# A change to a kernel

A Trainium2 kernel in Tile for eight cores. Each change is traced through the code before it is run; then its result is given, and at the end why.

## The inputs

From the reference program:

~~~python
D_MODEL = 1024
BATCH = 1
SEQ = 256
DEPTH = 1
HEAD_DIM = 64
N_GROUPS = 4
GROUP_WIDTH = D_MODEL // N_GROUPS
H_FOX = GROUP_WIDTH // HEAD_DIM
H_DIFF = GROUP_WIDTH // HEAD_DIM
DIFF_QK_DIM = HEAD_DIM // 2
H_DSA = GROUP_WIDTH // HEAD_DIM
H_IDX = 4
D_IDX = 64
K_SEL_MAX = 256
CONV_CH = GROUP_WIDTH
CONV_WIDTH = 31
Q_BLOCK = 128
NUM_BUCKETS = 32
MAX_DISTANCE = 128
N_BIAS_HEADS = H_DIFF + H_DSA
N_EXPERTS = 32
TOP_K = 4
D_FF = D_MODEL
SWIGLU_LIMIT = 7.0
SWIGLU_ALPHA = 1.702
FORGET_BIAS_INIT = 4.0
DEEPNORM_ALPHA = (2 * DEPTH) ** 0.25
DEEPNORM_BETA = (8 * DEPTH) ** -0.25
LN_EPS = 1e-5
IN_WIDTHS = (GROUP_WIDTH, GROUP_WIDTH, GROUP_WIDTH, H_FOX,
             GROUP_WIDTH, GROUP_WIDTH, GROUP_WIDTH,
             GROUP_WIDTH, GROUP_WIDTH, GROUP_WIDTH, H_IDX * D_IDX, D_IDX, H_IDX,
             2 * CONV_CH)
N_IN = sum(IN_WIDTHS)
SPLIT_POINTS = tuple(sum(IN_WIDTHS[:i + 1]) for i in range(len(IN_WIDTHS) - 1))
V_SLOTS = (2, 6, 9)
F_SLOT = 3
~~~

The reference program's inputs, by name, type and shape, before any split over the cores:

~~~text
x: bfloat16 [1, 256, 1024]
rel_bias: bfloat16 [32, 8]
w_in: bfloat16 [1, 1024, 3144]
forget_b: bfloat16 [1, 4]
diff_lambda: bfloat16 [1, 4, 32]
diff_norm_g: bfloat16 [1, 64]
conv_w: bfloat16 [1, 31, 256]
conv_b: bfloat16 [1, 256]
conv_ln_g: bfloat16 [1, 256]
conv_ln_b: bfloat16 [1, 256]
w_out: bfloat16 [1, 1024, 1024]
ln1_g: bfloat16 [1, 1024]
ln1_b: bfloat16 [1, 1024]
router_w: bfloat16 [1, 1024, 32]
router_b: bfloat16 [1, 32]
w_gu: bfloat16 [1, 32, 1024, 2048]
b_gu: bfloat16 [1, 32, 2048]
w_down: bfloat16 [1, 32, 1024, 1024]
b_down: bfloat16 [1, 32, 1024]
ln2_g: bfloat16 [1, 1024]
ln2_b: bfloat16 [1, 1024]
~~~

## The kernel

This version passes the check below. Parts that the changes do not touch are left out, as marked.

~~~python
import math
import ml_dtypes
import numpy as np
import concourse.bass as bass
import concourse.tile as tile
from concourse import mybir
BF = mybir.dt.bfloat16
F32 = mybir.dt.float32
ALU = mybir.AluOpType
ACT = mybir.ActivationFunctionType
AX = mybir.AxisListType
GROUPS = [list(range(8))]
ALPHA = 2.0 ** 0.25
EPS = 1e-5
NEG = -1e30
CAP = 64
NBF = ml_dtypes.bfloat16
FQ, FK, FV, FF = 0, 256, 512, 768
DQ, DK, DV = 772, 1028, 1284
SQ, SK, SV = 1540, 1796, 2052
# ... lines 21 to 40 left out
    ident = np.eye(128, dtype=np.float32)
    oh = np.zeros((2, 32, 512), np.float32)
    mask = np.zeros((2, 128, 256), np.float32)
# ... lines 44 to 48 left out
        oh[b, bk[ok], j[ok]] = 1.0
        oh[b, 0, j[~ok]] = 1.0
        mask[b] = NEG * (np.arange(256)[None, :] > 128 * b + 127 - np.arange(128)[:, None])
# ... lines 52 to 60 left out
def kernel(tc: tile.TileContext, ins: dict, outs: list) -> None:
# ... lines 62 to 74 left out
    t_own = nc.inline_tensor(own_np.reshape(8, 128, 64).astype(NBF), name="t_own")
    t_mask = nc.inline_tensor(mask_np.astype(NBF), name="t_mask")
    bias_dram = nc.dram_tensor("bias_rows", [2, 512], BF)
    pid = nc.partition_id()
# ... lines 79 to 82 left out
    def rsqrt(o, i, bias):
        nc.scalar.activation(out=o, in_=i, func=ACT.Ln, bias=bias)
        nc.scalar.activation(out=o, in_=o, func=ACT.Exp, scale=-0.5)
    EN = mybir.EngineType
    with tc.sbuf_pool(name="const", bufs=1) as cp, tc.sbuf_pool(name="wts", bufs=9) as wp, \
            tc.manual_schedule(engines={EN.PE, EN.DVE, EN.Activation, EN.Pool}):
        with tc.sbuf_pool(name="front", bufs=1) as fp:
            xs = fp.tile([128, 2, 1024], BF, name="xs")
# ... lines 91 to 94 left out
            ident, flip, i4 = ct[:, 0:128], ct[:, 128:256], ct[:, 256:288]
# ... lines 96 to 98 left out
            w_in = ins["w_in"][0].rearrange("(k p) c -> p k c", p=128)
            wi = fp.tile([128, 8, 324], BF, name="wi")
            nc.sync.dma_start(out=wi[:], in_=w_in[:, :, IQ:IQ + 324])
            oh = fp.tile([32, 512], BF, name="oh")
            nc.gpsimd.dma_start(out=oh[:], in_=t_oh[bass.ds(blk, 1), :, :].rearrange("o r c -> (o r) c"))
            rel = fp.tile([32, 2], BF, name="rel")
            nc.gpsimd.dma_start(out=rel[:].unsqueeze(2), in_=ins["rel_bias"].rearrange("b (t h) -> b t h", t=2)[:, :, bass.ds(h, 1)])
            mask = fp.tile([128, 256], BF, name="mask")
            nc.gpsimd.dma_start(out=mask[:], in_=t_mask[bass.ds(blk, 1), :, :].rearrange("o r c -> (o r) c"))
            wc = fp.tile([128, 8, 64], BF, name="wc")
# ... lines 109 to 115 stand in the diff
            nc.vector.memset(cwr[:], 0.0)
            nc.gpsimd.dma_start(out=cwr[0:31, :], in_=ins["conv_w"][0])
            cb = fp.tile([1, 32], BF, name="cb")
            nc.gpsimd.dma_start(out=cb[:], in_=ins["conv_b"][0:1, :])
            wf = fp.tile([128, 8, 1], BF, name="wf")
# ... lines 121 to 138 stand in the diff
                wd_t.append(wp.tile([128, 2, 1024], BF, name="wd", bufs=8))
            issued = []
            def sync_dep(i, on):
                tc.add_manual_dep(i.ins, on.ins.name, mybir.DependencyInfo(mybir.DependencyClass.Sync, mybir.DependencyReason.DATA), reason="weights queue")
            def load_weights(n, after=None):
                for _ in range(n):
                    j = len(issued)
                    e, part = j // 3, j % 3
                    if part < 2:
                        src = ins["w_gu"][0, e].rearrange("(k p) c -> p k c", p=128)[:, 4 * part:4 * part + 4, :]
                        dm = nc.sync.dma_start(out=wg_t[e][:, 4 * part:4 * part + 4, :], in_=src)
                    else:
                        dm = nc.sync.dma_start(out=wd_t[e][:], in_=ins["w_down"][0, e].rearrange("(k p) c -> p k c", p=128))
                    if j >= 2:
                        sync_dep(dm, issued[j - 2])
                    elif after is not None:
                        sync_dep(dm, after)
                    issued.append(dm)
            ones = cp.tile([128, 128], BF, name="ones")
            nc.vector.memset(ones[:], 1.0)
            eps = cp.tile([128, 1], F32, name="eps")
            nc.vector.memset(eps[:], EPS)
            epsd = cp.tile([128, 1], F32, name="epsd")
            nc.vector.memset(epsd[:], 64 * EPS)
            c40 = cp.tile([128, 1], F32, name="c40")
            nc.vector.memset(c40[:], 40.0)
            onesf = fp.tile([128, 128], F32, name="onesf")
# ... lines 166 to 171 stand in the diff
            nc.vector.memset(lgs[:], 3e38)
            bgu = cp.tile([128, 512], BF, name="bgu")
            nc.vector.memset(bgu[:], 0.0)
            xh = cp.tile([128, 2, 1024], BF, name="xh")
            with tc.psum_pool(name="pf", bufs=1) as pf:
                def ps(tag, shape, dt=F32, bufs=2):
                    return pf.tile(shape, dt, tag=tag, name=tag, bufs=bufs)
                xT = fp.tile([128, 8, 256], BF, name="xT")
                for k in range(0, 8, 2):
                    tp = ps("big", [128, 2, 2, 128], BF)
# ... lines 182 to 186 left out
                xq = fp.tile([128, 8, 128], BF, name="xq")
                nc.vector.tensor_copy(out=xq[:, :, ::-1], in_=xT[:, :, bass.ds(blk * 128, 128)])
                def proj(w, mov, m, n):
                    p = ps("pj", [m, n])
                    for k in range(8):
                        nc.tensor.matmul(p[:], w(k), mov(k), start=k == 0, stop=k == 7)
                    return p
                ikT = fp.tile([128, 256], BF, name="ikT")
                p = ps("pj", [128, 256])
                for j in range(2):
# ... lines 197 to 202 stand in the diff
                    nc.scalar.copy(out=iqT[:, i, :], in_=p[:])
# ... lines 204 to 211 stand in the diff
                    for hh in (i, i + 2):
# ... lines 213 to 241 stand in the diff
                m8 = fp.tile([128, 8], F32, name="m8")
                def top8():
                    nc.vector.max(out=m8[:], in_=sco[:])
                    nc.vector.match_replace(out=sco[:], in_to_replace=m8[:], in_values=sco[:], imm_value=-3e38)
                p = proj(lambda k: wc[:, k, :], lambda k: xT[:, k, :], 64, 256)
                th = fp.tile([32, 256], F32, name="th")
                def sigmoid(o, i, c):
                    nc.scalar.activation(out=o, in_=i, func=ACT.Relu, bias=c)
                    nc.scalar.activation(out=o, in_=o, func=ACT.Exp, scale=-1.0, bias=c)
                    nc.scalar.activation(out=o, in_=o, func=ACT.Ln, bias=1.0)
                    nc.scalar.activation(out=o, in_=o, func=ACT.Exp, scale=-1.0)
                cwp = ps("sm", [32, 32], BF)
                nc.tensor.transpose(cwp[:], cwr[:], ident[0:32, 0:32])
                sigmoid(th[:], p[32:64, :], c40[0:32, :])
                top8()
                top8()
                for j in range(4):
                    g0 = 1 if j == 3 else 0
                    r0 = 2 - j + 4 * g0
                    nc.scalar.copy(out=cwt[32 * j:32 * j + 32, g0:8], in_=cwp[:, r0:31:4])
                nc.vector.tensor_tensor(out=h4[0:32, 28:284], in0=p[0:32, :], in1=th[:], op=ALU.mult)
                cl = fp.tile([128, 8, 32], BF, name="cl")
                nc.gpsimd.tensor_tensor(out=cl[:], in0=i4.unsqueeze(1).to_broadcast([128, 8, 32]),
# ... lines 265 to 273 stand in the diff
                nc.scalar.copy(out=kT[:], in_=p[:])
# ... lines 275 to 288 stand in the diff
                nc.scalar.activation(out=ab[:], in_=ff[:], func=ACT.Abs)
                nc.scalar.activation(out=ab[:], in_=ab[:], func=ACT.Exp, scale=-1.0)
                nc.scalar.activation(out=ab[:], in_=ab[:], func=ACT.Ln, bias=1.0)
                sp = fp.tile([128, 2], F32, name="sp")
                nc.scalar.activation(out=sp[:], in_=ff[:], func=ACT.Relu, scale=-1.0)
# ... lines 294 to 346 stand in the diff
                csend = fp.tile([64, 4, 2, 16], BF, name="csend")
                nm = fp.tile([128, 4], F32, name="nm")
                sm = fp.tile([128, 4], F32, name="sm")
                rc = fp.tile([128, 4], F32, name="rc")
                pr = fp.tile([128, 4, 256], BF, name="pr")
                def rowmax(i, s):
                    nc.vector.tensor_reduce(out=nm[:, i:i + 1], in_=s, axis=AX.X, op=ALU.max, negate=True)
                def expo(i, s):
                    nc.scalar.activation(out=pr[:, i, :], in_=s, func=ACT.Exp, bias=nm[:, i:i + 1], accum_out=sm[:, i:i + 1])
                def pv(i, vi, name):
                    tp = ps("sm", [128, 2, 128], BF)
                    for u in range(2):
                        nc.tensor.transpose(tp[:, u, :], pr[:, i, u * 128:(u + 1) * 128], flip)
                    pT = fp.tile([128, 2, 128], BF, name=name + "T")
                    nc.scalar.copy(out=pT[:], in_=tp[:])
                    y = ps("pj", [64, 128])
# ... lines 363 to 435 stand in the diff
                with tc.collective(replica_groups=GROUPS, shared_outs=[yall[:], ycall[:]], sems=2) as cc:
                    cc.remote_dma_broadcast_einops(yall[:], send[:], remote_sem=cc.sems[0], repeat="R p f -> S p R f")
# ... lines 438 to 477 stand in the diff
                nc.vector.tensor_tensor(out=zv[:, :, 0:1], in0=zt[:, :, 1:2], in1=zv[:, :, 0:1], op=ALU.subtract)
# ... lines 479 to 490 stand in the diff
                    nc.vector.scalar_tensor_tensor(out=lgs[:, w, 0:32], in0=lsum[:, w, :], scalar=zv[:, w, 0:1], in1=lt[:, w, :], op0=ALU.mult, op1=ALU.add)
                t8 = fp.tile([128, 2, 8], F32, name="t8")
                nv = fp.tile([128, 2], F32, name="nv")
                mk = fp.tile([128, 2, 36], F32, name="mk")
                ex = fp.tile([128, 2, 32], F32, name="ex")
# ... lines 496 to 498 left out
                nc.vector.tensor_scalar(out=nv[:].unsqueeze(2), in0=t8[:, :, 0:1], scalar1=-1.0, scalar2=None, op0=ALU.mult)
# ... lines 500 to 506 left out
                pps = ps("sm", [128, 3, 16])
# ... lines 508 to 526 left out
        with tc.psum_pool(name="pm", bufs=1) as pm, tc.sbuf_pool(name="moe", bufs=3) as mp, tc.sbuf_pool(name="late", bufs=1) as lp:
# ... lines 528 to 533 left out
            def onehot(S, SG, es, p):
                n = es.stop - es.start
                for u in range(2):
                    nc.vector.tensor_tensor(out=S[:, u, :, :], in0=posm[:, u, es].unsqueeze(2).to_broadcast([128, n, CAP]),
                                            in1=slot[:, CAP * p:CAP * p + CAP].unsqueeze(1).to_broadcast([128, n, CAP]), op=ALU.is_equal)
                    nc.gpsimd.tensor_tensor(out=SG[:, u, :, :], in0=S[:, u, :, :], in1=gh[:, u, es].unsqueeze(2).to_broadcast([128, n, CAP]), op=ALU.mult)
            def gather(S, xg, n, ks=range(8)):
                per = 512 // n
                for k in range(ks.start, ks.stop, per):
                    gp = pm.tile([128, per, n], F32, tag="g", name="gp", bufs=3)
                    for kk in range(per):
                        for u in range(2):
# ... lines 546 to 552 stand in the diff
            def first(j, xg, x0):
                gu = pm.tile([128, 2, 4, CAP], F32, tag="gu", name="gu", bufs=1)
                for i in range(2):
                    e = 2 * j + i
                    for q in range(4):
                        t, mt = q // 2, q % 2
                        cols = slice(256 * mt + t, 256 * mt + 256, 2)
                        nc.tensor.matmul(gu[:, i, q, :], bgu[:, cols], ident[:, e:e + 1].to_broadcast([128, CAP]), start=True, stop=False)
# ... lines 561 to 563 left out
            def swiglu(gu, x=""):
# ... lines 565 to 568 left out
                th = mp.tile([128, 2, 2, CAP], F32, name="th" + x, bufs=nb)
                nc.scalar.activation(out=th[:], in_=g[:], func=ACT.Tanh, scale=0.851)
                up = mp.tile([128, 2, 2, CAP], F32, name="up" + x, bufs=nb)
# ... lines 572 to 594 left out
            def more(e, p):
                with tc.If(nmax[e] > p):
# ... lines 597 to 602 left out
                    gather(Sx[:].unsqueeze(2), xgx, 128)
                    gu = pm.tile([128, 512], F32, tag="gu", name="gu", bufs=1)
                    nc.tensor.matmul(gu[:], ident[:, e:e + 1].to_broadcast([128, 128]), bgu[:], start=True, stop=False)
                    for k in range(8):
                        nc.tensor.matmul(gu[:], xgx[:, k, 0, :], wg_t[e][:, k, :], start=False, stop=k == 7)
                    gps = pm.tile([128, 2, 128], BF, tag="g", name="gps", bufs=3)
                    for u in range(2):
                        nc.tensor.transpose(gps[:, u, :], SGx[:, u, :], ident)
                    G = mp.tile([128, 2, 128], BF, name="Gx", bufs=1)
# ... lines 612 to 630 stand in the diff
                        for c in range(2):
                            nc.tensor.matmul(yps[c][:], hT[:, f, :], wd_t[e][:, f, c * 512:(c + 1) * 512], start=f == 0, stop=f == 1)
                    for c in range(2):
                        (nc.scalar.copy, nc.vector.tensor_copy)[c](out=ysb[:, c * 512:(c + 1) * 512], in_=yps[c][:])
# ... lines 635 to 638 left out
            def select(q):
                S_t.append(mp.tile([128, 2, 4, CAP], BF, name="S", bufs=2))
                SG_t.append(mp.tile([128, 2, 4, CAP], BF, name="SG"))
                onehot(S_t[q], SG_t[q], slice(4 * q, 4 * q + 4), 0)
                xg_t.append(mp.tile([128, 8, 4, CAP], BF, name="xg", bufs=2))
# ... lines 644 to 700 left out
            with tc.collective(replica_groups=GROUPS, shared_outs=[got[:]], sems=1) as cc:
                cc.remote_dma_broadcast_einops(got[:], part[:], remote_sem=cc.sems[0], rearrange="R (S a) w f -> S (R a) w f")
                cc.wait_inc(cc.sems[0], 16, acquire=[got[:]])
            zf = pm.tile([128, 256], F32, tag="gu", name="zf", bufs=1)
# ... lines 705 to 728 left out
            with tc.collective(replica_groups=GROUPS, shared_outs=[fall[:]], sems=1) as cc:
                cc.remote_dma_broadcast_einops(fall[:], fin[:], remote_sem=cc.sems[0], repeat="R p f -> S p R f")
                cc.wait_inc(cc.sems[0], 16, acquire=[fall[:]])
# ... lines 732 to 736 left out
~~~

## The check

Each version is built for the chip and then run in the instruction-level simulator with its race detector on. The run must end, and the outputs must be finite and agree with the reference within bounds. A version can fail by a data race, a semaphore race, a deadlock, NaN or inf, wrong values, a read of memory that it has not written, or a refusal by the build. The simulator fills memory that was never written with NaN and refuses most reads of bytes that still belong to an earlier tile. Tile gives a tile its slot at its first write; tiles of one tag take their slots in the order in which the code first writes them, while other ready work may be reordered; a deadlock over slots is found when the kernel is built.

## Change 1, to the kernel above

~~~diff
--- before.py
+++ after.py
@@ -109,7 +109,7 @@
             nc.sync.dma_start(out=wc[:, :, 0:32], in_=w_in[:, :, bass.ds(CU + pid * 32, 32)])
             nc.sync.dma_start(out=wc[:, :, 32:64], in_=w_in[:, :, bass.ds(CU + 256 + pid * 32, 32)])
             wh = fp.tile([128, 8, 9, 64], BF, name="wh")
-            slots = [(2, FK), (3, SK), (0, FQ), (1, SQ), (4, FV), (5, SV), (6, DV), (8, DK), (7, DQ)]
+            slots = [(2, FK), (3, SK), (0, FQ), (1, SQ), (8, DK), (7, DQ), (4, FV), (5, SV), (6, DV)]
             for n, (i, base) in enumerate(slots):
                 nc.sync.dma_start(out=wh[:, :, i, :], in_=w_in[:, :, bass.ds(base + h * 64, 64)])
             cwr = fp.tile([32, 32], BF, name="cwr")
@@ -121,18 +121,6 @@
             nc.gpsimd.dma_start(out=wf[:], in_=w_in[:, :, bass.ds(FF + h, 1)])
             fb = fp.tile([128, 1], F32, name="fb")
             nc.gpsimd.dma_start(out=fb[:], in_=ins["forget_b"][0:1, 0:1].to_broadcast([128, 1]))
-            dl = fp.tile([128, 4, 32], BF, name="dl")
-            nc.sync.dma_start(out=dl[:], in_=ins["diff_lambda"][0:1, :, :].to_broadcast([128, 4, 32]))
-            prow = fp.tile([32, 128], BF, name="prow")
-            nc.vector.memset(prow[:], 0.0)
-            for src, r0, n, w in (("conv_ln_g", 16, 4, 64), ("conv_ln_b", 20, 4, 64), ("diff_norm_g", 24, 1, 64), ("ln1_g", 0, 8, 128), ("ln1_b", 8, 8, 128)):
-                nc.sync.dma_start(out=prow[r0:r0 + n, 0:w], in_=ins[src][0].rearrange("(r c) -> r c", c=w))
-            rw = fp.tile([128, 8, 32], BF, name="rw")
-            nc.sync.dma_start(out=rw[:], in_=ins["router_w"][0].rearrange("(k p) e -> p k e", p=128))
-            rb = fp.tile([1, 32], BF, name="rb")
-            nc.sync.dma_start(out=rb[:], in_=ins["router_b"][:, :])
-            wo = fp.tile([64, 16, 128], BF, name="wo")
-            nc.sync.dma_start(out=wo[:], in_=ins["w_out"][0].rearrange("(s p) c -> p s c", p=64))
             wg_t, wd_t = [], []
             for e in range(16):
                 wg_t.append(wp.tile([128, 8, 512], BF, name="wg"))
@@ -166,6 +154,8 @@
             nc.vector.memset(onesf[:], 1.0)
             cwt = fp.tile([128, 8], BF, name="cwt")
             nc.vector.memset(cwt[:], 0.0)
+            prow = fp.tile([32, 128], BF, name="prow")
+            nc.vector.memset(prow[:], 0.0)
             h4 = fp.tile([128, 28 + 256 + 4], BF, name="h4")
             nc.vector.memset(h4[:], 0.0)
             lgs = fp.tile([128, 2, 36], F32, name="lgs")
@@ -197,6 +187,18 @@
                     for k in range(8):
                         nc.tensor.matmul(p[64 * j:64 * j + 64, :], wi[:, k, 256:320], xT[:, k, :], start=k == 0, stop=k == 7)
                 nc.vector.tensor_copy(out=ikT[:], in_=p[:])
+                bps = ps("sm", [2, 512])
+                nc.tensor.matmul(bps[:], rel[:], oh[:], start=True, stop=True)
+                brow = fp.tile([2, 512], BF, name="brow")
+                nc.scalar.copy(out=brow[:], in_=bps[:])
+                bwr = nc.scalar.dma_start(out=bias_dram[:, :], in_=brow[:])
+                bias = []
+                for i in range(2):
+                    t = fp.tile([128, 256], BF, name=f"bias{i}")
+                    bld = nc.sync.dma_start(out=t[:], in_=bass.AP(bias_dram, i * 512, [[1, 128], [1, 256]]))
+                    bias.append(t)
+                def later(dm):
+                    sync_dep(dm, bwr)
                 iqT = fp.tile([128, 2, 128], BF, name="iqT")
                 for i in range(2):
                     p = proj(lambda k: wi[:, k, i * 128:(i + 1) * 128], lambda k: xq[:, k, :], 128, 128)
@@ -204,8 +206,6 @@
                 iw = fp.tile([128, 4], F32, name="iw")
                 p = proj(lambda k: xq[:, k, :], lambda k: wi[:, k, 320:324], 128, 4)
                 nc.vector.tensor_copy(out=iw[:], in_=p[:])
-                bps = ps("sm", [2, 512])
-                nc.tensor.matmul(bps[:], rel[:], oh[:], start=True, stop=True)
                 sc_ps = [ps("big", [128, 2, 256]) for _ in range(2)]
                 rel_s = fp.tile([128, 4, 256], F32, name="rel_s")
                 for i in range(2):
@@ -213,29 +213,30 @@
                         r = 64 * i
                         nc.tensor.matmul(sc_ps[i][:, hh // 2, :], iqT[r:r + 64, hh // 2, :], ikT[r:r + 64, :], start=True, stop=True)
                     nc.scalar.activation(out=rel_s[:, 2 * i:2 * i + 2, :], in_=sc_ps[i][:], func=ACT.Relu)
-                brow = fp.tile([2, 512], BF, name="brow")
-                nc.scalar.copy(out=brow[:], in_=bps[:])
-                nc.sync.dma_start(out=bias_dram[:, :], in_=brow[:])
-                bias = []
-                for i in range(2):
-                    t = fp.tile([128, 256], BF, name=f"bias{i}")
-                    bld = nc.sync.dma_start(out=t[:], in_=bass.AP(bias_dram, i * 512, [[1, 128], [1, 256]]))
-                    bias.append(t)
-                load_weights(6, bld)
-                nc.sync.dma_start(out=bgu[0:16, :], in_=ins["b_gu"][0])
+                dl = fp.tile([128, 4, 32], BF, name="dl")
+                later(nc.sync.dma_start(out=dl[:], in_=ins["diff_lambda"][0:1, :, :].to_broadcast([128, 4, 32])))
+                for src, r0, n, w in (("conv_ln_g", 16, 4, 64), ("conv_ln_b", 20, 4, 64), ("diff_norm_g", 24, 1, 64), ("ln1_g", 0, 8, 128), ("ln1_b", 8, 8, 128)):
+                    later(nc.sync.dma_start(out=prow[r0:r0 + n, 0:w], in_=ins[src][0].rearrange("(r c) -> r c", c=w)))
+                rw = fp.tile([128, 8, 32], BF, name="rw")
+                later(nc.sync.dma_start(out=rw[:], in_=ins["router_w"][0].rearrange("(k p) e -> p k e", p=128)))
+                rb = fp.tile([1, 32], BF, name="rb")
+                later(nc.sync.dma_start(out=rb[:], in_=ins["router_b"][:, :]))
+                wo = fp.tile([64, 16, 128], BF, name="wo")
+                later(nc.sync.dma_start(out=wo[:], in_=ins["w_out"][0].rearrange("(s p) c -> p s c", p=64)))
+                later(nc.sync.dma_start(out=bgu[0:16, :], in_=ins["b_gu"][0]))
                 bdn = cp.tile([16, 1024], BF, name="bdn")
-                nc.sync.dma_start(out=bdn[:], in_=ins["b_down"][0])
+                later(nc.sync.dma_start(out=bdn[:], in_=ins["b_down"][0]))
                 own = cp.tile([128, 2, 32], BF, name="own")
-                nc.sync.dma_start(out=own[:], in_=t_own[bass.ds(pid, 1), :, :].rearrange("o r (u c) -> (o r) u c", u=2))
+                later(nc.sync.dma_start(out=own[:], in_=t_own[bass.ds(pid, 1), :, :].rearrange("o r (u c) -> (o r) u c", u=2)))
                 r1g = cp.tile([32, 1024], BF, name="r1g")
                 r1b = cp.tile([32, 1024], BF, name="r1b")
                 for t, src in ((r1g, "ln1_g"), (r1b, "ln1_b")):
-                    nc.sync.dma_start(out=t[:], in_=ins[src][0:1, :].to_broadcast([32, 1024]))
+                    later(nc.sync.dma_start(out=t[:], in_=ins[src][0:1, :].to_broadcast([32, 1024])))
                 l2 = cp.tile([128, 2, 256], BF, name="l2")
                 for t, src in ((0, "ln2_g"), (1, "ln2_b")):
                     for q in range(4):
-                        nc.sync.dma_start(out=l2[32 * q:32 * q + 32, t, :], in_=ins[src][0:1, 256 * q:256 * q + 256].to_broadcast([32, 256]))
-                load_weights(48 - len(issued))
+                        later(nc.sync.dma_start(out=l2[32 * q:32 * q + 32, t, :], in_=ins[src][0:1, 256 * q:256 * q + 256].to_broadcast([32, 256])))
+                load_weights(48, bld)
                 sco = fp.tile([128, 256], F32, name="sco")
                 for n, (hh, row) in enumerate(((0, 0), (2, 1), (1, 2), (3, 3))):
                     nc.vector.scalar_tensor_tensor(out=sco[:], in0=rel_s[:, row, :], scalar=iw[:, hh:hh + 1], in1=mask[:] if n == 0 else sco[:], op0=ALU.mult, op1=ALU.add)
@@ -265,9 +266,6 @@
                                         in1=cwt[:].unsqueeze(2).to_broadcast([128, 8, 32]), op=ALU.mult)
                 for j in range(1, 4):
                     nc.gpsimd.tensor_copy(out=h4[32 * j:32 * j + 32, 28 + j:28 + j + 256], in_=h4[0:32, 28:284])
-                ut = fp.tile([128, 2, 256], F32, name="ut")
-                nc.gpsimd.memset(ut[:], 1.0)
-                nc.gpsimd.affine_select(out=ut[:], in_=ut[:], pattern=[[-128, 2], [1, 256]], compare_op=ALU.is_ge, fill=0.0, base=0, channel_multiplier=-1)
                 whf = wh[:].rearrange("p k s c -> p k (s c)")
                 kT = fp.tile([128, 256], BF, name="kT")
                 p = proj(lambda k: whf[:, k, 128:256], lambda k: xT[:, k, :], 128, 256)
@@ -275,14 +273,41 @@
                 qT = fp.tile([128, 128], BF, name="qT")
                 p = proj(lambda k: whf[:, k, 0:128], lambda k: xq[:, k, :], 128, 128)
                 nc.scalar.activation(out=qT[:], in_=p[:], func=ACT.Copy, scale=0.125)
+                dkT = fp.tile([64, 256], BF, name="dkT")
+                p = proj(lambda k: wh[:, k, 8, :], lambda k: xT[:, k, :], 64, 256)
+                nc.scalar.copy(out=dkT[:], in_=p[:])
+                dqT = fp.tile([64, 128], BF, name="dqT")
+                p = proj(lambda k: wh[:, k, 7, :], lambda k: xq[:, k, :], 64, 128)
+                nc.scalar.activation(out=dqT[:], in_=p[:], func=ACT.Copy, scale=32 ** -0.5)
+                cps = ps("sm", [128, 2, 32])
+                for u in range(2):
+                    nc.tensor.matmul(cps[:, u, :], ones[0:1, :], cb[:], start=True, stop=False)
+                    for g in range(8):
+                        o = 28 - 4 * (7 - g) + 128 * u
+                        nc.tensor.matmul(cps[:, u, :], h4[:, o:o + 128], cl[:, g, :], start=False, stop=g == 7)
+                cmine = fp.tile([128, 2, 32], BF, name="cmine")
+                nc.scalar.copy(out=cmine[:], in_=cps[:])
+                call = fp.tile([16, 2, 8, 32], BF, name="call")
+                with tc.collective(replica_groups=GROUPS, shared_outs=[call[:]], sems=1) as cc:
+                    cc.remote_dma_broadcast_einops(call[:], cmine[:], remote_sem=cc.sems[0], rearrange="R (S a) u f -> S a u R f")
+                    cc.wait_inc(cc.sems[0], 16, acquire=[call[:]])
+                ut = fp.tile([128, 2, 256], F32, name="ut")
+                nc.gpsimd.memset(ut[:], 1.0)
+                nc.gpsimd.affine_select(out=ut[:], in_=ut[:], pattern=[[-128, 2], [1, 256]], compare_op=ALU.is_ge, fill=0.0, base=0, channel_multiplier=-1)
+                s_dm = [ps("sc", [128, 2, 256]) for _ in range(2)]
+                s_d0, s_d1, s_fx, s_sx = s_dm[0][:, 0, :], s_dm[0][:, 1, :], s_dm[1][:, 0, :], s_dm[1][:, 1, :]
+                for m, s in ((0, s_d0), (1, s_d1)):
+                    nc.tensor.matmul(s, dqT[32 * m:32 * m + 32, :], dkT[32 * m:32 * m + 32, :], start=True, stop=False)
+                    nc.tensor.matmul(s, ident, bias[0][:], start=False, stop=False)
+                    nc.tensor.matmul(s, ident, mask[:], start=False, stop=True)
                 v = fp.tile([128, 2, 3, 64], BF, name="v")
                 ff = fp.tile([128, 2], F32, name="ff")
                 for u in range(2):
                     p = ps("pj", [128, 193])
                     for k in range(8):
+                        nc.tensor.matmul(p[:, 192:193], xT[:, k, u * 128:(u + 1) * 128], wf[:, k, :], start=k == 0, stop=k == 7)
+                    for k in range(8):
                         nc.tensor.matmul(p[:, 0:192], xT[:, k, u * 128:(u + 1) * 128], whf[:, k, 256:448], start=k == 0, stop=k == 7)
-                    for k in range(8):
-                        nc.tensor.matmul(p[:, 192:193], xT[:, k, u * 128:(u + 1) * 128], wf[:, k, :], start=k == 0, stop=k == 7)
                     nc.scalar.activation(out=ff[:, u:u + 1], in_=p[:, 192:193], func=ACT.Identity, bias=fb[:])
                     nc.scalar.copy(out=v[:, u, :, :], in_=p[:, 0:192].rearrange("p (s c) -> p s c", s=3))
                 ab = fp.tile([128, 2], F32, name="ab")
@@ -294,53 +319,15 @@
                 nc.gpsimd.tensor_tensor(out=sp[:], in0=sp[:], in1=ab[:], op=ALU.add)
                 spb = fp.tile([128, 2, 128], F32, name="spb")
                 nc.gpsimd.tensor_tensor(out=spb[:], in0=onesf[:].unsqueeze(1).to_broadcast([128, 2, 128]), in1=sp[:].unsqueeze(2).to_broadcast([128, 2, 128]), op=ALU.mult)
-                cps = ps("sm", [128, 2, 32])
-                for u in range(2):
-                    nc.tensor.matmul(cps[:, u, :], ones[0:1, :], cb[:], start=True, stop=False)
-                    for g in range(8):
-                        o = 28 - 4 * (7 - g) + 128 * u
-                        nc.tensor.matmul(cps[:, u, :], h4[:, o:o + 128], cl[:, g, :], start=False, stop=g == 7)
-                cmine = fp.tile([128, 2, 32], BF, name="cmine")
-                nc.scalar.copy(out=cmine[:], in_=cps[:])
-                call = fp.tile([16, 2, 8, 32], BF, name="call")
-                with tc.collective(replica_groups=GROUPS, shared_outs=[call[:]], sems=1) as cc:
-                    cc.remote_dma_broadcast_einops(call[:], cmine[:], remote_sem=cc.sems[0], rearrange="R (S a) u f -> S a u R f")
-                    cc.wait_inc(cc.sems[0], 16, acquire=[call[:]])
-                dkT = fp.tile([64, 256], BF, name="dkT")
-                p = proj(lambda k: wh[:, k, 8, :], lambda k: xT[:, k, :], 64, 256)
-                nc.scalar.copy(out=dkT[:], in_=p[:])
-                dqT = fp.tile([64, 128], BF, name="dqT")
-                p = proj(lambda k: wh[:, k, 7, :], lambda k: xq[:, k, :], 64, 128)
-                nc.scalar.activation(out=dqT[:], in_=p[:], func=ACT.Copy, scale=32 ** -0.5)
-                s_dm = [ps("sc", [128, 2, 256]) for _ in range(2)]
-                s_fx, s_d0, s_d1, s_sx = s_dm[0][:, 0, :], s_dm[0][:, 1, :], s_dm[1][:, 0, :], s_dm[1][:, 1, :]
-                for m, s in ((0, s_d0), (1, s_d1)):
-                    nc.tensor.matmul(s, dqT[32 * m:32 * m + 32, :], dkT[32 * m:32 * m + 32, :], start=True, stop=False)
-                    nc.tensor.matmul(s, ident, bias[0][:], start=False, stop=False)
-                    nc.tensor.matmul(s, ident, mask[:], start=False, stop=True)
                 nc.tensor.matmul(s_sx, qT[64:128, :], kT[64:128, :], start=True, stop=False)
                 nc.tensor.matmul(s_sx, ident, bias[1][:], start=False, stop=False)
                 nc.tensor.matmul(s_sx, ident, mask[:], start=False, stop=False)
-                nc.tensor.matmul(s_fx, qT[0:64, :], kT[0:64, :], start=True, stop=False)
-                nc.tensor.matmul(s_fx, ident, mask[:], start=False, stop=False)
-                for u in range(2):
-                    nc.tensor.matmul(s_fx, spb[:, u, :], ut[:, u, :], start=False, stop=u == 1)
                 pp = ps("sm", [128, 32], BF)
                 nc.tensor.transpose(pp[:], prow[:], ident[0:32, 0:32])
                 prm = cp.tile([128, 32], F32, name="prm")
                 nc.scalar.copy(out=prm[:], in_=pp[:])
                 prmb = fp.tile([128, 8], BF, name="prmb")
                 nc.scalar.copy(out=prmb[:], in_=pp[:, 8:16])
-                rwg = fp.tile([128, 8, 32], BF, name="rwg")
-                nc.gpsimd.tensor_tensor(out=rwg[:], in0=rw[:], in1=prm[:, 0:8].unsqueeze(2).to_broadcast([128, 8, 32]), op=ALU.mult)
-                gwp = ps("sm", [128, 2, 32])
-                for k in range(8):
-                    nc.tensor.matmul(gwp[:, 0, :], ones[:], rwg[:, k, :], start=k == 0, stop=k == 7)
-                nc.tensor.matmul(gwp[:, 1, :], ones[0:1, :], rb[:], start=True, stop=False)
-                for k in range(8):
-                    nc.tensor.matmul(gwp[:, 1, :], prmb[:, k:k + 1].to_broadcast([128, 128]), rw[:, k, :], start=False, stop=k == 7)
-                gw = fp.tile([128, 2, 32], F32, name="gw")
-                nc.scalar.copy(out=gw[:], in_=gwp[:])
                 lp2 = fp.tile([128, 2, 32], F32, name="lp2")
                 nc.gpsimd.tensor_tensor(out=lp2[:], in0=dl[:, 0::2, :], in1=dl[:, 1::2, :], op=ALU.mult)
                 send = fp.tile([64, 384], BF, name="send")
@@ -363,73 +350,68 @@
                     for u in range(2):
                         nc.tensor.matmul(y[:], v[:, u, vi, :], pT[:, u, :], start=u == 0, stop=u == 1)
                     return y
-                for _ in range(4):
+                for _ in range(6):
                     top8()
-                rowmax(1, s_d0)
-                expo(1, s_d0)
-                top8()
-                rowmax(2, s_d1)
-                expo(2, s_d1)
-                ls = fp.tile([128, 2], F32, name="ls")
-                for i in range(2):
-                    nc.scalar.activation(out=lp2[:, i, :], in_=lp2[:, i, :], func=ACT.Copy, accum_out=ls[:, i:i + 1])
-                nc.scalar.activation(out=ls[:], in_=ls[:], func=ACT.Exp)
-                top8()
-                rowmax(0, s_fx)
-                expo(0, s_fx)
-                cs = fp.tile([16, 2, 2], F32, name="cs")
-                cx = fp.tile([16, 2, 2], F32, name="cx")
-                cj = fp.tile([16, 256], F32, name="cj")
-                xn = fp.tile([16, 2, 256], BF, name="xn")
-                cv = call[:].rearrange("p u r f -> p u (r f)")
-                for u in range(2):
-                    nc.scalar.activation(out=cj[:], in_=cv[:, u, :], func=ACT.Copy, accum_out=cs[:, u, 0:1])
-                    nc.scalar.activation(out=cj[:], in_=cv[:, u, :], func=ACT.Square, accum_out=cs[:, u, 1:2])
-                nc.gpsimd.tensor_scalar(out=cs[:, :, 0:1], in0=cs[:, :, 0:1], scalar1=-1.0 / 256, scalar2=None, op0=ALU.mult)
-                nc.gpsimd.tensor_scalar(out=cs[:, :, 1:2], in0=cs[:, :, 1:2], scalar1=1.0 / 256, scalar2=None, op0=ALU.mult)
-                nc.gpsimd.tensor_tensor(out=cx[:, :, 0:1], in0=cs[:, :, 0:1], in1=cs[:, :, 0:1], op=ALU.mult)
-                nc.gpsimd.tensor_tensor(out=cx[:, :, 0:1], in0=cs[:, :, 1:2], in1=cx[:, :, 0:1], op=ALU.subtract)
-                rsqrt(cx[:, :, 0:1], cx[:, :, 0:1], eps[0:16, :])
-                nc.gpsimd.tensor_tensor(out=cx[:, :, 1:2], in0=cs[:, :, 0:1], in1=cx[:, :, 0:1], op=ALU.mult)
                 sel = fp.tile([128, 256], BF, name="sel")
                 nc.vector.tensor_scalar(out=sel[:], in0=sco[:], scalar1=-2.9e38, scalar2=NEG, op0=ALU.is_gt, op1=ALU.mult)
                 nc.tensor.matmul(s_sx, ident, sel[:], start=False, stop=True)
-                nc.vector.reciprocal(out=rc[:, 0:3], in_=sm[:, 0:3])
+                nc.tensor.matmul(s_fx, qT[0:64, :], kT[0:64, :], start=True, stop=False)
+                nc.tensor.matmul(s_fx, ident, mask[:], start=False, stop=False)
+                for u in range(2):
+                    nc.tensor.matmul(s_fx, spb[:, u, :], ut[:, u, :], start=False, stop=u == 1)
+                ls = fp.tile([128, 2], F32, name="ls")
+                nc.vector.tensor_reduce(out=ls[:], in_=lp2[:], axis=AX.X, op=ALU.add)
+                rowmax(1, s_d0)
+                rowmax(2, s_d1)
+                nc.scalar.activation(out=ls[:], in_=ls[:], func=ACT.Exp)
+                expo(1, s_d0)
+                expo(2, s_d1)
+                rowmax(3, s_sx)
+                expo(3, s_sx)
+                bs = fp.tile([16, 2, 6], F32, name="bs")
+                mv = fp.tile([16, 2, 2], F32, name="mv")
+                xn = fp.tile([16, 2, 256], BF, name="xn")
+                cv = call[:].rearrange("p u r f -> p u (r f)")
+                for u in range(2):
+                    nc.vector.bn_stats(out=bs[:, u, :], in_=cv[:, u, :])
+                    nc.vector.bn_aggr(out=mv[:, u, :], in_=bs[:, u, :])
+                rsqrt(mv[:, :, 1:2], mv[:, :, 1:2], eps[0:16, :])
+                rowmax(0, s_fx)
+                expo(0, s_fx)
                 nlam = fp.tile([128, 1], F32, name="nlam")
                 nc.vector.scalar_tensor_tensor(out=nlam[:], in0=ls[:, 1:2], scalar=-0.2, in1=ls[:, 0:1], op0=ALU.add, op1=ALU.subtract)
+                nc.vector.reciprocal(out=rc[:, 1:4], in_=sm[:, 1:4])
                 nc.vector.tensor_scalar(out=rc[:, 2:3], in0=rc[:, 2:3], scalar1=nlam[:], scalar2=None, op0=ALU.mult)
-                nc.scalar.activation(out=pr[:, 2, :], in_=pr[:, 2, :], func=ACT.Identity, scale=rc[:, 2:3])
-                rowmax(3, s_sx)
-                expo(3, s_sx)
-                nc.vector.tensor_scalar(out=pr[:, 0, :], in0=pr[:, 0, :], scalar1=rc[:, 0:1], scalar2=None, op0=ALU.mult)
-                y_fx = pv(0, 0, "fx")
+                nc.vector.tensor_scalar(out=pr[:, 2, :], in0=pr[:, 2, :], scalar1=rc[:, 2:3], scalar2=None, op0=ALU.mult)
                 nc.vector.scalar_tensor_tensor(out=pr[:, 1, :], in0=pr[:, 1, :], scalar=rc[:, 1:2], in1=pr[:, 2, :], op0=ALU.mult, op1=ALU.add)
-                nc.vector.reciprocal(out=rc[:, 3:4], in_=sm[:, 3:4])
+                y_df = pv(1, 2, "df")
+                for u in range(2):
+                    nc.vector.tensor_scalar(out=xn[:, u, :], in0=cv[:, u, :], scalar1=mv[:, u, 0:1], scalar2=mv[:, u, 1:2], op0=ALU.subtract, op1=ALU.mult)
                 nc.vector.tensor_scalar(out=pr[:, 3, :], in0=pr[:, 3, :], scalar1=rc[:, 3:4], scalar2=None, op0=ALU.mult)
-                y_df = pv(1, 2, "df")
-                nc.vector.tensor_copy(out=send[:, 0:128], in_=y_fx[:])
+                tp = ps("big", [64, 4, 2, 16], BF)
+                for u in range(2):
+                    for c in range(4):
+                        nc.tensor.transpose(tp[:, c, u, :], xn[:, u, c * 64:(c + 1) * 64], ident[0:16, 0:16])
+                y_sx = pv(3, 1, "sx")
                 ysq = fp.tile([64, 128], BF, name="ysq")
                 nc.scalar.activation(out=ysq[:], in_=y_df[:], func=ACT.Square)
-                y_sx = pv(3, 1, "sx")
-                msq = ps("sm", [64, 128])
+                msq = ps("big", [64, 128])
                 nc.tensor.matmul(msq[:], ones[0:64, 0:64], ysq[:], start=True, stop=True)
-                for u in range(2):
-                    nc.scalar.activation(out=xn[:, u, :], in_=cv[:, u, :], func=ACT.Identity, scale=cx[:, u, 0:1], bias=cx[:, u, 1:2])
-                tp = ps("big", [64, 4, 2, 16], BF)
-                for u in range(2):
-                    for c in range(4):
-                        nc.tensor.transpose(tp[:, c, u, :], xn[:, u, c * 64:(c + 1) * 64], ident[0:16, 0:16])
-                rms = fp.tile([64, 128], F32, name="rms")
-                rsqrt(rms[:], msq[:], epsd[0:64, :])
-                nc.scalar.copy(out=send[:, 256:384], in_=y_sx[:])
-                dngf = fp.tile([64, 1], F32, name="dngf")
-                nc.vector.tensor_scalar(out=dngf[:], in0=prm[0:64, 24:25], scalar1=6.4, scalar2=None, op0=ALU.mult)
                 lin = fp.tile([64, 4, 32], F32, name="lin")
                 for c in range(4):
                     nc.vector.tensor_scalar(out=lin[:, c, :], in0=tp[:, c, :, :].rearrange("p u a -> p (u a)"), scalar1=prm[0:64, 16 + c:17 + c], scalar2=prm[0:64, 20 + c:21 + c], op0=ALU.mult, op1=ALU.add)
+                nc.vector.reciprocal(out=rc[:, 0:1], in_=sm[:, 0:1])
+                nc.vector.tensor_scalar(out=pr[:, 0, :], in0=pr[:, 0, :], scalar1=rc[:, 0:1], scalar2=None, op0=ALU.mult)
+                dngf = fp.tile([64, 1], F32, name="dngf")
+                nc.vector.tensor_scalar(out=dngf[:], in0=prm[0:64, 24:25], scalar1=6.4, scalar2=None, op0=ALU.mult)
+                rms = fp.tile([64, 128], F32, name="rms")
+                rsqrt(rms[:], msq[:], epsd[0:64, :])
                 nc.vector.scalar_tensor_tensor(out=send[:, 128:256], in0=y_df[:], scalar=dngf[:], in1=rms[:], op0=ALU.mult, op1=ALU.mult)
+                y_fx = pv(0, 0, "fx")
+                nc.vector.tensor_copy(out=send[:, 256:384], in_=y_sx[:])
                 tn = fp.tile([64, 4, 32], F32, name="tn")
                 sigmoid(tn[:], lin[:], c40[0:64, :])
+                nc.vector.tensor_copy(out=send[:, 0:128], in_=y_fx[:])
                 nc.vector.tensor_tensor(out=csend[:].rearrange("p c u a -> p c (u a)"), in0=lin[:], in1=tn[:], op=ALU.mult)
                 yall = fp.tile([64, 8, 384], BF, name="yall")
                 ycall = fp.tile([64, 4, 2, 8, 16], BF, name="ycall")
@@ -438,40 +420,55 @@
                     cc.remote_dma_broadcast_einops(ycall[:], csend[:], remote_sem=cc.sems[1], repeat="R p c u a -> S p c u R a")
                     cc.wait_inc(cc.sems[0], 16, acquire=[yall[:]])
                     cc.wait_inc(cc.sems[1], 16, acquire=[ycall[:]])
+                rwg = fp.tile([128, 8, 32], BF, name="rwg")
+                rwf = fp.tile([128, 8, 32], F32, name="rwf")
+                rwl = fp.tile([128, 8, 32], BF, name="rwl")
+                nc.gpsimd.tensor_tensor(out=rwf[:], in0=rw[:], in1=prm[:, 0:8].unsqueeze(2).to_broadcast([128, 8, 32]), op=ALU.mult)
+                nc.gpsimd.tensor_copy(out=rwg[:], in_=rwf[:])
+                nc.gpsimd.tensor_tensor(out=rwl[:], in0=rwf[:], in1=rwg[:], op=ALU.subtract)
+                gwp = ps("sm", [128, 2, 32])
+                for k in range(8):
+                    nc.tensor.matmul(gwp[:, 0, :], ones[:], rwg[:, k, :], start=k == 0, stop=False)
+                    nc.tensor.matmul(gwp[:, 0, :], ones[:], rwl[:, k, :], start=False, stop=k == 7)
+                nc.tensor.matmul(gwp[:, 1, :], ones[0:1, :], rb[:], start=True, stop=False)
+                for k in range(8):
+                    nc.tensor.matmul(gwp[:, 1, :], prmb[:, k:k + 1].to_broadcast([128, 128]), rw[:, k, :], start=False, stop=k == 7)
+                gw = fp.tile([128, 2, 32], F32, name="gw")
+                nc.scalar.copy(out=gw[:], in_=gwp[:])
                 zp = ps("pj", [128, 2, 128])
-                z = fp.tile([128, 2, 130], F32, name="z")
+                z = fp.tile([128, 2, 128], F32, name="z")
+                zb = fp.tile([128, 2, 128], BF, name="zb")
                 zsq = fp.tile([128, 128], F32, name="zsq")
-                zmm = []
+                lgm = fp.tile([128, 2, 34], F32, name="lgm")
+                ztp = ps("big", [128, 2, 128], BF)
                 for u in range(2):
                     for n in range(16):
                         if n < 12:
                             w = yall[:, 2 * (n % 4) + u, (n // 4) * 128:(n // 4 + 1) * 128]
                         else:
                             w = ycall[:, n - 12, u, :, :].rearrange("p r a -> p (r a)")
-                        zmm.append(nc.tensor.matmul(zp[:, u, :], w, wo[:, n, :], start=n == 0, stop=n == 15))
-                    nc.vector.scalar_tensor_tensor(out=z[:, u, 0:128], in0=xs[:, u, bass.ds(pid * 128, 128)], scalar=ALPHA, in1=zp[:, u, :], op0=ALU.mult, op1=ALU.add, accum_out=z[:, u, 128:129])
-                    nc.scalar.activation(out=zsq[:], in_=z[:, u, 0:128], func=ACT.Square, accum_out=z[:, u, 129:130])
-                zb = fp.tile([128, 2, 128], BF, name="zb")
-                nc.vector.tensor_copy(out=zb[:], in_=z[:, :, 0:128])
-                ztp = ps("big", [128, 2, 128], BF)
+                        nc.tensor.matmul(zp[:, u, :], w, wo[:, n, :], start=n == 0, stop=n == 15)
+                    nc.vector.scalar_tensor_tensor(out=z[:, u, :], in0=xs[:, u, bass.ds(pid * 128, 128)], scalar=ALPHA, in1=zp[:, u, :], op0=ALU.mult, op1=ALU.add, accum_out=lgm[:, u, 32:33])
+                    nc.vector.tensor_copy(out=zb[:, u, :], in_=z[:, u, :])
+                    nc.scalar.activation(out=zsq[:], in_=z[:, u, :], func=ACT.Square, accum_out=lgm[:, u, 33:34])
                 for u in range(2):
                     nc.tensor.transpose(ztp[:, u, :], zb[:, u, :], ident)
                 zbT = fp.tile([128, 2, 128], BF, name="zbT")
-                nc.scalar.copy(out=zbT[:], in_=ztp[:])
+                nc.vector.tensor_copy(out=zbT[:], in_=ztp[:])
                 lgp = ps("sm", [128, 2, 32])
                 for u in range(2):
-                    nc.tensor.matmul(lgp[:, u, :], zbT[:, u, :], rwg[:, bass.ds(pid, 1), :].rearrange("p o e -> p (o e)"), start=True, stop=True)
-                lgm = fp.tile([128, 2, 32], F32, name="lgm")
-                nc.scalar.copy(out=lgm[:], in_=lgp[:])
-                zall = fp.tile([128, 2, 8, 130], F32, name="zall")
-                lgall = fp.tile([128, 2, 8, 32], F32, name="lgall")
+                    for i, wr in enumerate((rwg, rwl)):
+                        nc.tensor.matmul(lgp[:, u, :], zbT[:, u, :], wr[:, bass.ds(pid, 1), :].rearrange("p o e -> p (o e)"), start=i == 0, stop=i == 1)
+                nc.scalar.copy(out=lgm[:, :, 0:32], in_=lgp[:])
+                zall = fp.tile([128, 2, 8, 128], BF, name="zall")
+                lgall = fp.tile([128, 2, 8, 34], F32, name="lgall")
                 with tc.collective(replica_groups=GROUPS, shared_outs=[zall[:], lgall[:]], sems=2) as cc:
-                    cc.remote_dma_broadcast_einops(zall[:], z[:], remote_sem=cc.sems[0], repeat="R p u f -> S p u R f")
+                    cc.remote_dma_broadcast_einops(zall[:], zb[:], remote_sem=cc.sems[0], repeat="R p u f -> S p u R f")
                     cc.remote_dma_broadcast_einops(lgall[:], lgm[:], remote_sem=cc.sems[1], repeat="R p u f -> S p u R f")
                     cc.wait_inc(cc.sems[0], 16, acquire=[zall[:]])
                     cc.wait_inc(cc.sems[1], 16, acquire=[lgall[:]])
                 zt = fp.tile([128, 2, 2], F32, name="zt")
-                nc.vector.tensor_reduce(out=zt[:], in_=zall[:, :, :, 128:130].rearrange("p u r c -> p u c r"), axis=AX.X, op=ALU.add)
+                nc.vector.tensor_reduce(out=zt[:], in_=lgall[:, :, :, 32:34].rearrange("p u r c -> p u c r"), axis=AX.X, op=ALU.add)
                 nc.vector.tensor_scalar(out=zt[:], in0=zt[:], scalar1=1.0 / 1024, scalar2=None, op0=ALU.mult)
                 zv = fp.tile([128, 2, 2], F32, name="zv")
                 nc.vector.tensor_tensor(out=zv[:, :, 0:1], in0=zt[:, :, 0:1], in1=zt[:, :, 0:1], op=ALU.mult)
@@ -479,12 +476,12 @@
                 rsqrt(zv[:, :, 0:1], zv[:, :, 0:1], eps[:])
                 nc.vector.scalar_tensor_tensor(out=zv[:, :, 1:2], in0=zt[:, :, 0:1], scalar=-1.0, in1=zv[:, :, 0:1], op0=ALU.mult, op1=ALU.mult)
                 def xhat(u):
-                    nc.scalar.activation(out=xh[:, u, :], in_=zall[:, u, :, 0:128], func=ACT.Identity, scale=zv[:, u, 0:1], bias=zv[:, u, 1:2])
+                    nc.scalar.activation(out=xh[:, u, :], in_=zall[:, u, :, :], func=ACT.Identity, scale=zv[:, u, 0:1], bias=zv[:, u, 1:2])
                 xhat(0)
                 msk = fp.tile([128, 2, 16], BF, name="msk")
                 lsum = fp.tile([128, 2, 32], F32, name="lsum")
                 lt = fp.tile([128, 2, 32], F32, name="lt")
-                nc.vector.tensor_reduce(out=lsum[:], in_=lgall[:].rearrange("p u r e -> p u e r"), axis=AX.X, op=ALU.add)
+                nc.vector.tensor_reduce(out=lsum[:], in_=lgall[:, :, :, 0:32].rearrange("p u r e -> p u e r"), axis=AX.X, op=ALU.add)
                 for w in range(2):
                     nc.vector.scalar_tensor_tensor(out=lt[:, w, :], in0=gw[:, 0, :], scalar=zv[:, w, 1:2], in1=gw[:, 1, :], op0=ALU.mult, op1=ALU.add)
                 for w in range(2):
@@ -546,7 +543,7 @@
                             nc.tensor.matmul(gp[:, kk, :], xh[:, u, (k + kk) * 128:(k + kk + 1) * 128], S[:, u, :, :].rearrange("p e c -> p (e c)"), start=u == 0, stop=u == 1)
                     for kk in range(per):
                         i, o, c = gp[:, kk, :], xg[:, k + kk, :, :].rearrange("p e c -> p (e c)"), k + kk
-                        if kk % 2 == 0:
+                        if (k // per) % 2 == 0:
                             nc.vector.tensor_scalar(out=o, in0=i, scalar1=prm[:, c:c + 1], scalar2=prm[:, 8 + c:9 + c], op0=ALU.mult, op1=ALU.add)
                         else:
                             nc.scalar.activation(out=o, in_=i, func=ACT.Identity, scale=prm[:, c:c + 1], bias=prm[:, 8 + c:9 + c])
@@ -612,19 +609,19 @@
                     nc.scalar.copy(out=G[:], in_=gps[:])
                     hx = mp.tile([128, 2, 128], BF, name="hx", bufs=1)
                     hT = mp.tile([128, 2, 128], BF, name="hTx", bufs=1)
+                    guv = gu[:].rearrange("p (c t) -> p c t", t=2)
+                    gate = mp.tile([128, 256], F32, name="gx", bufs=1)
+                    nc.vector.tensor_scalar(out=gate[:], in0=guv[:, :, 0], scalar1=7.0, scalar2=None, op0=ALU.min)
+                    th = mp.tile([128, 256], F32, name="thx", bufs=1)
+                    nc.scalar.activation(out=th[:], in_=gate[:], func=ACT.Tanh, scale=0.851)
+                    up = mp.tile([128, 256], F32, name="upx", bufs=1)
+                    nc.vector.tensor_scalar(out=up[:], in0=guv[:, :, 1], scalar1=7.0, scalar2=-7.0, op0=ALU.min, op1=ALU.max)
+                    nc.vector.scalar_tensor_tensor(out=up[:], in0=up[:], scalar=1.0, in1=gate[:], op0=ALU.add, op1=ALU.mult)
+                    nc.vector.scalar_tensor_tensor(out=hx[:].rearrange("p f c -> p (f c)"), in0=th[:], scalar=1.0, in1=up[:], op0=ALU.add, op1=ALU.mult)
                     tp = pm.tile([128, 2, 128], BF, tag="g", name="tp", bufs=3)
                     for f in range(2):
-                        guv = gu[:, 256 * f:256 * f + 256].rearrange("p (c t) -> p c t", t=2)
-                        gate = mp.tile([128, 128], F32, name="gx")
-                        nc.vector.tensor_scalar(out=gate[:], in0=guv[:, :, 0], scalar1=7.0, scalar2=None, op0=ALU.min)
-                        th = mp.tile([128, 128], F32, name="thx")
-                        nc.scalar.activation(out=th[:], in_=gate[:], func=ACT.Tanh, scale=0.851)
-                        up = mp.tile([128, 128], F32, name="upx")
-                        nc.vector.tensor_scalar(out=up[:], in0=guv[:, :, 1], scalar1=7.0, scalar2=-7.0, op0=ALU.min, op1=ALU.max)
-                        nc.vector.scalar_tensor_tensor(out=up[:], in0=up[:], scalar=1.0, in1=gate[:], op0=ALU.add, op1=ALU.mult)
-                        nc.vector.scalar_tensor_tensor(out=hx[:, f, :], in0=th[:], scalar=1.0, in1=up[:], op0=ALU.add, op1=ALU.mult)
                         nc.tensor.transpose(tp[:, f, :], hx[:, f, :], ident)
-                        nc.scalar.copy(out=hT[:, f, :], in_=tp[:, f, :])
+                    nc.scalar.copy(out=hT[:], in_=tp[:])
                     ysb = mp.tile([128, 1024], BF, name="ysbx", bufs=1)
                     yps = [pm.tile([128, 512], F32, tag=("g", "gu")[c], name="yp", bufs=(3, 1)[c]) for c in range(2)]
                     for f in range(2):
~~~

### Trace

1. Hunks in order.
   - `slots` is reordered: slot index and base stay paired, so only the DMA order into `wh` changes.
   - The `dl`, `prow`, `rw`, `rb`, `wo` loads leave the head. The `prow` tile and memset move down to the other memsets.
   - The bias block (`bps` "sm", `brow`, `bias_dram`, `bias`) moves up. The DRAM write goes to `nc.scalar`, and `later` ties DMAs to `bwr`.
   - The moved loads get `later`; the weights become one `load_weights(48, bld)`.
   - `dkT`, `dqT`, `cps`, the `call` collective and the d0/d1 scores move ahead of `v`. `ut` moves after the collective. The two matmul groups of `v` swap. `s_dm` is re-paired.
   - `rwg` and `gwp` move behind the `yall` collective. The softmax section is reordered; `bn_stats`/`bn_aggr` come in; `msq` goes to "big".
   - `rwf` and `rwl` are added; `z` loses two columns and `lgm` gains two; `zall` becomes BF.
   - `gather` alternates engines per tile; `more` handles 256 columns at once.

2. `wh` coverage. Indices 2,3,0,1,8,7,4,5,6 are all nine, each with its former base (8 DK, 7 DQ, 6 DV). The readers `wh[:, k, 8, :]`, `wh[:, k, 7, :]` and `whf[:, k, 256:448]` (slots 4 to 6) get the same contents.

3. `prow`: could the memset land after a load? `nc.vector.memset(prow[:], 0.0)` precedes the `later(...)` writes in code, and Tile orders overlapping writes. The rows loaded are 16-19, 20-23, 24, 0-7 and 8-15; the rest is zero. The transpose into `pp` follows and reads defined bytes.

4. Bias round trip. `brow` is copied by ACT, then `bwr = nc.scalar.dma_start(out=bias_dram[:, :], ...)`, then two sync reads of `bias_dram`. The write is on ACT's row and the reads on SP's. The Trainium skill's DMA page says even one queue does not order a DMA behind another's write, only the completion semaphore does. So the old SP-to-SP pair also needed a wait, and the tracked read-after-write through `bias_dram` supplies one whichever queue issues. The reads cover 0..382 and 512..894 of 1024 elements, inside what was written.

5. Does `later` close a cycle? `bwr` waits on `brow`, that on `bps`, that on `rel` and `oh`, which are Pool-queue loads issued at the head. PE before `bps` needs only `xs`, `xT`, `ct` and `wi`. None of these is behind a `later` DMA. Every consumer (`dl` in `lp2`, `prow` in `pp`, `rw`, `rb`, `wo`) comes after `bwr` in code. No cycle.

6. `load_weights(48, bld)`: j=0 and j=1 wait on `bld`; j=2 waits on issued[0]; j=47 waits on issued[45]. e=15, part=2 is the last. Slots are 9 for `wg` and 8 for `wd`, so expert 8's `wd` and expert 9's `wg` wait for a release in the MoE phase. Does a load needed earlier sit behind them? All `later` loads are written before the call, and `wh` before that, so a wait there holds up no front load. Closed.

7. PSUM slots: big, pj, sm and sc at two each make eight banks.
   - "pj": `y_df`, `y_sx`, then `y_fx` takes `y_df`'s slot. `y_df`'s last read is `out=send[:, 128:256], in0=y_df[:]`, written before `pv(0, 0, "fx")`. That needs `rms`, which needs `msq`, issued on PE before `pv(0...)`. No cycle.
   - `zp` takes `y_sx`'s slot, freed by `send[:, 256:384]`.
   - "big": after the two `sc_ps` come `tp` and `msq`. `ztp` takes `tp`'s slot after `lin` has read it; it is first written after the `zp` loop, though created before.
   - "sm": `bps`, `cwp`, `cps`, `pp`, three `tp`, `gwp`, `lgp`, `pps`, each read out by the next stage.

8. Accumulation groups; start clears a whole bank's bits on the quadrants it writes (Trainium skill, PSUM). Bank of `s_dm[0]`: d0 runs start to stop, then d1. Bank of `s_dm[1]`: `s_sx` starts and stays open over three matmuls. Does `s_fx` start before `s_sx` stops? The stop is `nc.tensor.matmul(s_sx, ident, sel[:], start=False, stop=True)`, and `nc.tensor.matmul(s_fx, qT[0:64, :] ..., start=True` stands after it on the same in-order engine. Had `s_fx` kept its old place the partial sum would be lost; the move avoids that. In `v`, column 192 finishes before 0:192 starts: bits clear, data stays. `gwp` row 0 takes 16 matmuls with start only at k=0 on `rwg` and stop on `rwl` at k=7; row 1 begins afterwards. `lgp` closes u=0 before u=1.

9. Bank conflicts: `rowmax(3, s_sx)` on DVE and `s_fx` on PE share a bank, as do `expo(3)` on ACT and `rowmax(0)`. All belong to one tile, and Tile serializes same-bank pairs of different engines within a tensor.

10. In-order engine cycle in the softmax section. DVE: sel, ls, rowmax 1, 2, 3, bn, rowmax 0, nlam, rc, pr2, pr1, xn, pr3, lin, pr0, send. ACT: exp ls, expo 1, 2, 3, rsqrt mv, expo 0, pT df, pT sx, ysq, rms, pT fx. PE: sel, fx, df, tp, sx, msq, fx transposes.
    - `lin` waits on `tp`, which waits on `xn`, earlier on DVE.
    - `y_sx` needs `pr3`, before `lin`.
    - `msq` needs `ysq`, and ACT reaches that after pT sx.
    - `mv` needs `call`, whose send depends on nothing later than `cps`. If its wait blocks Pool, `ut`, `spb` and `lp2` come late, but no peer's `cps` needs them.
    No cycle appears.

11. Values in that section. `top8` count: 2 + 6 = 8, as 2+4+1+1 before. `rc[:, 1:4]` reads `sm` 1..3 after expo 1, 2, 3; `rc[:, 0:1]` after expo 0. `ls` reduces [128,2,32] to [128,2] in F32. `bn_stats` takes [16,256] to six F32 values; `bn_aggr` gives mean and variance. `rsqrt` turns column 1 into the inverse deviation with eps, and `op0=ALU.subtract, op1=ALU.mult` is (x−mean)·rstd, equal to the former scale and bias. The 2-D [16,6] operand of `bn_aggr` is one statistics group; the Trainium skill does not say more on it.

12. `send` is written at 0:128, 128:256 and 256:384, all before the broadcast. All of `csend` is written by one multiply.

13. Router. `rwf` is F32, `rwg` its BF rounding, `rwl` the remainder; all on Pool in SBUF, ordered by Tile. `prm` is copied before. Logits and `gw` row 0 both use high plus low, so the mean correction stays consistent. `lgm` has 34 columns: 32 by the accumulator of the DVE op, 33 by Square, 0:32 by `lgp`'s copy; all precede the broadcast. `zt` sums 32:34 over eight cores, `lsum` sums 0:32.

14. `zall` as BF: wrong values? `xh` was already BF after normalization, so the added rounding has the same relative size, about 2^-9. Statistics stay F32, and the logits already came from `zb`. This costs a little accuracy but changes no selection input. Readers of `zall` or `z` in left-out lines cannot be checked.

15. Space: `zall` falls from 8320 to 4096 bytes, `cs`, `cx` and `cj` vanish; `rwf` and `rwl` add 1536. In "moe" the three tiles go from 3·512 to 1024 each. Net decrease.

16. `gather`: n=256 gives per=2, k=0,2,4,6 → DVE, ACT, DVE, ACT; n=128 gives per=4, k=0 and 4. Every `c` is still written once.

17. `more`: `guv` is [128,256,2]; `gate`, `th` and `up` are 256 wide, and `hx` flattened is 256. Both transposes precede the single `hT` copy. `yps[1]` takes the only "gu" slot; `gu`'s last read, `up`, comes before the transposes. The tag "upx" could meet `swiglu`'s `"up" + x`; the calls are left out.

18. Weighing: no certain fault found. The riskiest access is the re-paired score bank with `s_sx` held open; it is closed by the `stop=True` on `sel` written before `s_fx` starts. Remaining doubt lies in BF `zall` accuracy and unseen readers. The forecast is that the version passes.

Verdict before the run: it passes the check (chance of passing: 82 in 100).

### Result

The version failed with a data race.

~~~text
concourse.bass_interp.WorkerRaceCondition: Worker process crashed during simulation: 1 (exit code 1), 2 (exit code 1), 3 (exit code 1), 4 (exit code 1), 5 (exit code 1), 6 (exit code 1), 7 (exit code 1), 8 (exit code 1)
Worker 1 raised bass_rust.PsumBankConflict: PSUM bank conflict (core 0): PE WRITE(sc_489) and the earlier PE WRITE(sc_489) both use PSUM bank 6, partitions 0-31, and nothing orders them: the earlier instruction is PE instruction #242 and engine PE is only synchronized with PE instructions through #204. PSUM collision: two Tensor Engine matmuls from different row tiles (stationary operands at SBUF partitions 0 and 32, tiling mode 32x128) write the same PSUM bank quadrant (partitions 0-127 and 0-127) without ordering. The PE array runs different row tiles of one tiling mode concurrently; on trn2 [cut]
Prior Instruction I-491 :  PE Matmult out=[dt.float32@sc_489_set:[[512, 128], [1, 256]]] in=[dt.bfloat16@dkT_437_set:[[256, 32], [1, 256]], dt.bfloat16@dqT_448_set:[[128, 32], [1, 128]]] start_tensor_calc=True stop_tensor_calc=False tile_size=(32, 128) tile_position=(0, 0) ldweights=False  layer=timed_kernel
Current Instruction I-494 :  PE Matmult out=[dt.float32@sc_489_set+256:[[512, 128], [1, 256]]] in=[dt.bfloat16@dkT_437_set+8192:[[256, 32], [1, 256]], dt.bfloat16@dqT_448_set+4096:[[128, 32], [1, 128]]] start_tensor_calc=True stop_tensor_calc=False tile_size=(32, 128) tile_position=(32, 0) ldweights=False  layer=timed_kernel
Prior Instruction Traceback:
File "kernel.py", line 300, in kernel
nc.tensor.matmul(s, dqT[32 * m:32 * m + 32, :], dkT[32 * m:32 * m + 32, :], start=True, stop=False)
~~~

## Trying a fix

The message sets I-491, the earlier write (PE #242), against I-494. They are the opening matmuls of d0 and d1: `dkT` and `dqT` start at partition 0 and then 32, both in mode 32x128, and both write `sc_489`, bank 6, at columns 0 and 256. PE is synchronized with itself only through #204. The change's `s_d0, s_d1, s_fx, s_sx = s_dm[0]...` line put both scores in one bank. Queue order does not separate row tiles, and Tile adds no wait between these two TensorE writes. The same line pairs `s_sx` (rows 64 to 127) with `s_fx` (rows 0 to 63), again two row tiles of one size. Each pair needs separate banks. Restoring the old pairing separates both without a wait, and leaves every matmul where the change put it.

~~~diff
--- before.py
+++ after.py
@@ -296,5 +296,5 @@
                 nc.gpsimd.affine_select(out=ut[:], in_=ut[:], pattern=[[-128, 2], [1, 256]], compare_op=ALU.is_ge, fill=0.0, base=0, channel_multiplier=-1)
                 s_dm = [ps("sc", [128, 2, 256]) for _ in range(2)]
-                s_d0, s_d1, s_fx, s_sx = s_dm[0][:, 0, :], s_dm[0][:, 1, :], s_dm[1][:, 0, :], s_dm[1][:, 1, :]
+                s_fx, s_d0, s_d1, s_sx = s_dm[0][:, 0, :], s_dm[0][:, 1, :], s_dm[1][:, 0, :], s_dm[1][:, 1, :]
                 for m, s in ((0, s_d0), (1, s_d1)):
                     nc.tensor.matmul(s, dqT[32 * m:32 * m + 32, :], dkT[32 * m:32 * m + 32, :], start=True, stop=False)
~~~

Each bank now holds one 32-row and one 64-row score group, the pairing that passed before. d0 and d1 stop before `s_fx` and `s_sx` start, so no open sum loses its bits. `rowmax(1, s_d0)` now waits for `s_fx`, whose inputs need no later DVE or ACT work, so no cycle forms. PSUM space is unchanged. The remaining risk is a second fault in the large change, such as BF `zall` accuracy or a left-out reader. Chance of passing: 85 in 100.

The patched version passed the check.

The run confirms that the old pairing clears the reported collision; the patched version was not run on a chip. The patch cures the fault and keeps the new matmul order. It gives up the early reads of d0 and d1: `rowmax(1, s_d0)` now waits for `s_fx`, and `rowmax(2, s_d1)` for `s_sx`. "Each pair needs separate banks" is too strong, since a real wait between the two would do. No run tested the second pair alone.

## Why change 1 failed

The deciding rule is the one in the Trainium skill's PSUM page: two TensorE writes from different row tiles of one tiling mode may not be in one bank and quadrant together, and disjoint columns do not help. It is for software to order them. Before the change the two differential scores lay in `s_dm[0]` and `s_dm[1]`, so no wait between them was needed.

For a chip the rule is a real hazard: measured error 1004 at four or more columns. Here two full-height `ident` matmuls stand between the pair; whether the overlap could still occur was not run.

The trace in hindsight. Step 9 was too narrow. The pairs it listed are of different engines, and for them its rule, "Tile serializes same-bank pairs of different engines within a tensor", holds; but the rule says nothing of two PE writes, and the step listed no such pair. Step 8 looked at `s_dm[0]` only for accumulation bits and leaned on "the same in-order engine" for `s_sx` and `s_fx`; issue order was taken as enough without comparing row tiles. The slices `32 * m:32 * m + 32` beside the new tuple showed it before the run.

The pair `s_sx` and `s_fx` in `s_dm[1]` was missed too. Whether the waits between them order it was not run. In the patched version `s_fx` shares with d0, both at row 0, and `s_sx` with d1, whose depths of 64 and 32 are different modes. Step 18 took the re-paired bank with `s_sx` held open for the riskiest access and closed it by `stop=True`, which orders nothing between row tiles; the reported fault lay in the other bank.

To carry over. When scores are re-paired into PSUM banks, list for each matmul writing a bank the start partition and depth of its stationary operand, and the output quadrants. Two different starts in one tiling mode whose outputs share a bank and a quadrant need separate banks, separate quadrants, or a real wait or an explicit drain, even in disjoint columns and in program order.
